# A change to a kernel

A Trainium2 kernel in Tile. Each change is traced through the code before it is run; then its result is given, and at the end why.

## The inputs

From the reference program:

~~~python
D_MODEL = 1024
BATCH = 1
SEQ = 256
DEPTH = 2
N_A_LAYERS = DEPTH // 2
N_B_LAYERS = DEPTH - N_A_LAYERS
DN_HEADS = 8
DN_HEAD_K = 128
DN_HEAD_V = 128
DN_CONV = 4
DN_CHUNK = 64
DN_KEY_WIDTH = DN_HEADS * DN_HEAD_K
DN_VAL_WIDTH = DN_HEADS * DN_HEAD_V
DN_QKV_WIDTH = 2 * DN_KEY_WIDTH + DN_VAL_WIDTH
DN_IN_WIDTH = DN_QKV_WIDTH + DN_VAL_WIDTH + 2 * DN_HEADS
NSA_HEADS = 16
NSA_KV_GROUPS = 4
NSA_HEAD_DIM = 64
NSA_REP = NSA_HEADS // NSA_KV_GROUPS
NSA_WIDTH = NSA_HEADS * NSA_HEAD_DIM
N_BRANCH = 3
CMP_BLOCK = 32
CMP_STRIDE = 16
CMP_HIDDEN = 128
SEL_BLOCK = 64
SEL_TOPK = 16
WINDOW = 512
Q_BLOCK = 128
FORCED_SCORE = 1.0e4
NSA_IN_WIDTH = NSA_WIDTH + N_BRANCH * NSA_WIDTH + N_BRANCH * NSA_HEADS
SHARED_KV_WIDTH = N_BRANCH * 2 * NSA_KV_GROUPS * NSA_HEAD_DIM
ROPE_THETA = 10000.0
NORM_EPS = 1e-6
DEEPNORM_ALPHA = (2.0 * DEPTH) ** 0.25
DEEPNORM_BETA = (8.0 * DEPTH) ** -0.25
kernel_name = 'yoco_gdn_nsa_deepnorm_hybrid'
~~~

The reference program's inputs, by name, type and shape:

~~~text
x: float32 [1, 256, 1024]
a_w_in: float32 [1, 1024, 4112]
a_conv_w: float32 [1, 4, 3072]
a_a_log: float32 [1, 8]
a_dt_bias: float32 [1, 8]
a_norm_w: float32 [1, 128]
a_w_out: float32 [1, 1024, 1024]
a_ln_w: float32 [1, 1024]
a_ln_b: float32 [1, 1024]
s_w_kv: float32 [1024, 1536]
s_pe_k: float32 [32, 64]
s_pe_v: float32 [32, 64]
s_w1_k: float32 [32, 64, 128]
s_w2_k: float32 [128, 64]
s_w1_v: float32 [32, 64, 128]
s_w2_v: float32 [128, 64]
b_w_in: float32 [1, 1024, 4144]
b_w_out: float32 [1, 1024, 1024]
b_ln_w: float32 [1, 1024]
b_ln_b: float32 [1, 1024]
~~~

## The kernel

This version passes the check below. Parts that the changes do not touch are left out, as marked.

~~~python
import math
from contextlib import ExitStack
import numpy as np
import concourse.bass as bass
import concourse.tile as tile
from concourse import mybir
from concourse._compat import with_exitstack
F32 = mybir.dt.float32
F32R = mybir.dt.float32r
BF16 = mybir.dt.bfloat16
AF = mybir.ActivationFunctionType
ALU = mybir.AluOpType
AX = mybir.AxisListType
PSUM = bass.MemoryType.PSUM
P = 128
T = 256
D = 1024
NH = 8
SQRT2 = float((2.0 * 2) ** 0.25)
EPS = 1e-6
UNIT = 129 * 128
NRAW, NSPL, AHEAD, NPOOL, NWARM, FILL0 = 3, 8, 4, 320, 10, 8
NEG = -1e30
C_ID, C_TRI, C_SUF, C_M16, C_BLK, NCON_A = 0, 128, 256, 384, 512, 520
C_CM0, C_CM1, C_ROW, C_BD, C_ROPE, C_KC, NCON_B = 0, 272, 544, 548, 552, 1064, 1192
def make_consts():
    c = np.zeros((P, NCON_A), np.float32)
    p = np.arange(P)[:, None]
    f = np.arange(P)[None, :]
    c[:, C_ID:C_ID + P] = p == f
    c[:, C_TRI:C_TRI + P] = p <= f
# ... lines 32 to 46 left out
    def tab(pos):
        ang = pos.astype(np.float32)[:, None] * inv[None, :]
        co, si = np.cos(ang).astype(np.float32), np.sin(ang).astype(np.float32)
        return np.concatenate([co, co], 1), np.concatenate([-si, si], 1)
# ... lines 51 to 57 left out
    for i, a in enumerate((co, si)):
        a = np.concatenate([a.T, a.T], 0)
        c[:, C_KC + i * 64:C_KC + (i + 1) * 64] = np.tile(a, (1, 4))
    return ca, c
@with_exitstack
def trunk(ctx: ExitStack, tc: tile.TileContext, I: dict, out: bass.AP, dbg=None):
    nc = tc.nc
    V, S, G, PE = nc.vector, nc.scalar, nc.gpsimd, nc.tensor
    cp = ctx.enter_context(tc.tile_pool(name="cp", bufs=1))
    ring = ctx.enter_context(tc.tile_pool(name="ring", bufs=4))
    xp_ = ctx.enter_context(tc.tile_pool(name="xp", bufs=1))
    sm = ctx.enter_context(tc.tile_pool(name="sm", bufs=2))
    dr = ctx.enter_context(tc.tile_pool(name="dr", bufs=1, space=bass.MemoryType.DRAM))
    ph = ExitStack()
    pj = ph.enter_context(tc.tile_pool(name="pj", bufs=3, space=PSUM))
    pg = ph.enter_context(tc.tile_pool(name="pg", bufs=5, space=PSUM))
    b8 = ph.enter_context(tc.tile_pool(name="b8", bufs=7))
    b4 = ph.enter_context(tc.tile_pool(name="b4", bufs=3))
    wk = ph.enter_context(tc.tile_pool(name="wk", bufs=3))
    def big(name, shape, dt=F32):
        return b8.tile(shape, dt, tag="b8", name=name)
    def xtile(tag, name, dt=F32R, shape=(P, 8, T)):
        return xp_.tile(list(shape), dt, tag=tag, name=name)
    def bank(name):
        return pg.tile([P, 512], F32, tag="pg", name=name)
    def pjb(name):
        return pj.tile([P, 512], F32, tag="pj", name=name)
    def dump(name, ap):
        if dbg is not None and name in dbg:
            nc.sync.dma_start(dbg[name], ap)
    order = ([("wqkv", i) for i in range(24)] + [("wz", i) for i in range(8)] +
             [("wo", i) for i in range(8)] + [("skv", i) for i in range(4, 12)] +
             [("skv", i) for i in range(0, 4)] + [("bq", i) for i in range(4)] +
             [("w1", i) for i in range(4)] + [("bq", i) for i in range(4, 8)] +
             [("bz", i) for i in range(24)] + [("bo", i) for i in range(8)])
    index = {k: i for i, k in enumerate(order)}
    raws, splits = {}, {}
    state = {"l": 0, "s": 0}
    def load_to(n):
        while state["l"] < min(n, len(order)):
            k = order[state["l"]]
            t = ring.tile([P, 1024], F32, tag="raw", name=f"raw_{k[0]}_{k[1]}", bufs=NRAW)
            nc.sync.dma_start(t, I[k[0]][k[1]])
            raws[k] = t
            state["l"] += 1
    def split_to(n):
        while state["s"] < min(n, len(order)):
            load_to(state["s"] + NRAW)
            k = order[state["s"]]
            state["s"] += 1
            if k[0] == "w1":
                continue
            r = raws[k]
            h = ring.tile([P, 1024], F32R, tag="whi", name=f"hi_{k[0]}_{k[1]}", bufs=NSPL)
            l = ring.tile([P, 1024], F32R, tag="wlo", name=f"lo_{k[0]}_{k[1]}", bufs=NSPL)
            S.copy(h, r)
            for e, c in ((G, slice(0, NPOOL)), (V, slice(NPOOL, 1024))):
                e.tensor_tensor(l[:, c], r[:, c], h[:, c].bitcast(F32), op=ALU.subtract)
            splits[k] = (h, l)
    def get(k):
        split_to(index[k] + AHEAD)
        return raws[k] if k[0] == "w1" else splits[k]
    def fm_part(ps, k, half, ah, al_):
        wh, wl = get(k)
        wh = wh.rearrange("p (k f) -> p k f", k=8)
        wl = wl.rearrange("p (k f) -> p k f", k=8)
        for kt in range(4 * half, 4 * half + 4):
            PE.matmul(ps[:, 0:T], wh[:, kt, :], ah[:, kt, :], start=kt == 0, stop=False)
            PE.matmul(ps[:, 0:T], wh[:, kt, :], al_[:, kt, :], start=False, stop=False)
            PE.matmul(ps[:, 0:T], wl[:, kt, :], ah[:, kt, :], start=False, stop=kt == 7)
    def proj_fm(k, ah, al_, name):
        ps = pjb(name)
        for half in range(2):
            fm_part(ps, k, half, ah, al_)
        return ps
    def tm_part(ps, k, part, t, ah, al_):
        wh, wl = get(k)
        wh = wh.rearrange("p (k f) -> p k f", k=2)
        wl = wl.rearrange("p (k f) -> p k f", k=2)
        tt = slice(t * P, (t + 1) * P)
        for k4 in range(2):
            kt = part * 2 + k4
            PE.matmul(ps, ah[:, kt, tt], wh[:, k4, :], start=kt == 0, stop=False)
            PE.matmul(ps, al_[:, kt, tt], wh[:, k4, :], start=False, stop=False)
            PE.matmul(ps, ah[:, kt, tt], wl[:, k4, :], start=False, stop=kt == 7)
    fills = []
    def fill(n):
        for _ in range(n):
            if fills:
                fills.pop(0)()
    def add_tm(w, c, ts_, ah, al_, done):
        pst = {}
        def unit(part, t):
            if part == 0:
                pst[t] = pjb(f"p{w}{c}{t}")
            tm_part(pst[t], (w, 4 * c + part), part, t, ah, al_)
            if part == 3:
                done(c, t, pst[t])
        for part in range(4):
            for t in ts_:
                fills.append(lambda part=part, t=t: unit(part, t))
    xT = xtile("x1", "xT", F32)
    wba = cp.tile([P, 8, 16], F32, name="wba")
    nc.scalar.dma_start(wba, I["wba"])
# ... lines 162 to 164 left out
    al = cp.tile([P, 2, NH], F32, name="al")
    nc.scalar.dma_start(al, I["al"].partition_broadcast(P))
    con = cp.tile([P, NCON_A], F32, name="con")
    nc.gpsimd.dma_start(con, I["ca"])
    cw = cp.tile([P, 24, 4], F32, name="cw")
    nc.gpsimd.dma_start(cw, I["cw"])
    load_to(2)
    nw = cp.tile([P, 1], F32, name="nw")
    nc.gpsimd.dma_start(nw, I["nw"])
    ident = con[:, C_ID:C_ID + P]
    tri = con[:, C_TRI:C_TRI + P]
    ones = cp.tile([P, 1], F32, name="ones")
    V.memset(ones, 1.0)
    mhalf = cp.tile([P, 16], F32, name="mhalf")
    G.memset(mhalf, -0.5)
    phalf = cp.tile([P, 16], F32, name="phalf")
    G.memset(phalf, 0.5)
    xh = xtile("xh", "xh")
    xl = xtile("xl", "xl")
    for q in range(4):
        c = slice(2 * q, 2 * q + 2)
        S.copy(xh[:, c, :], xT[:, c, :])
        V.tensor_tensor(xl[:, c, :], xT[:, c, :], xh[:, c, :].bitcast(F32), op=ALU.subtract)
    gps = bank("gps")
    warm = wk.tile([P, 512], BF16, tag="dg", name="warm", bufs=2)
    V.memset(warm, 0.0)
    wps = pjb("warm")
    for _ in range(NWARM):
        PE.matmul(wps, warm[:, 0:P], warm, start=True, stop=True)
    for kt in range(8):
        PE.matmul(gps[0:16, T:2 * T], wba[:, kt, :], xT[:, kt, :], start=kt == 0, stop=kt == 7)
    split_to(2)
    ba = wk.tile([16, T], F32, tag="sq", name="ba", bufs=2)
    V.tensor_copy(ba, gps[0:16, T:2 * T])
    for t in range(2):
        PE.transpose(gps[:, t * 16:(t + 1) * 16], ba[:, t * P:(t + 1) * P], ident[0:16, 0:16])
    lg = gps[:, 0:32].rearrange("p (t a h) -> p t a h", t=2, a=2)
    ea = cp.tile([P, NH], F32, name="ea")
    S.activation(ea, al[:, 0, :], AF.Exp)
    beta = cp.tile([P, 2, NH], F32, name="beta")
# ... lines 205 to 207 left out
    s_ = cp.tile([P, 2, NH], F32, name="s_")
    V.tensor_tensor(s_, lg[:, :, 1, :], al[:, 1:2, :].to_broadcast([P, 2, NH]), op=ALU.add)
    na = cp.tile([P, 2, NH], F32, name="na")
    V.tensor_scalar(na, s_, -1.0, None, op0=ALU.mult)
    V.tensor_tensor(na, na, s_, op=ALU.min)
    e_ = cp.tile([P, 2, NH], F32, name="e_")
    S.activation(e_, na, AF.Exp)
    y_ = cp.tile([P, 2, NH], F32, name="y_")
    V.tensor_scalar_add(y_, e_, 2.0)
    V.reciprocal(y_, y_)
    V.tensor_tensor(y_, y_, e_, op=ALU.mult)
    y2 = cp.tile([P, 2, NH], F32, name="y2")
    V.tensor_tensor(y2, y_, y_, op=ALU.mult)
    po = cp.tile([P, 2, NH], F32, name="po")
    V.tensor_scalar(po, y2, 1.0 / 17.0, None, op0=ALU.mult)
    for k in (15, 13, 11, 9, 7, 5, 3):
        V.scalar_tensor_tensor(po, po, 1.0 / k, y2, op0=ALU.add, op1=ALU.mult)
    V.scalar_tensor_tensor(po, po, 1.0, y_, op0=ALU.add, op1=ALU.mult)
    V.tensor_scalar(s_, s_, 0.0, None, op0=ALU.max)
    V.scalar_tensor_tensor(po, po, 2.0, s_, op0=ALU.mult, op1=ALU.add)
    g = cp.tile([P, 2, NH], F32, name="g")
    for t in range(2):
# ... lines 230 to 233 left out
    gc = cp.tile([P, 24], F32, name="gc")
    def decay():
# ... lines 236 to 238 left out
        for q in range(2):
            hs = slice(4 * q, 4 * q + 4)
            rows = [bank(f"gr{q}{t}") for t in range(2)]
            for t in range(2):
                for h in range(4):
                    u = t * NH + 4 * q + h
                    PE.transpose(rows[t][:, h * P:(h + 1) * P], gc[:, u:u + 1].to_broadcast([P, P]), ident)
            r3 = [r.rearrange("p (h i) -> p h i", h=4) for r in rows]
            def col(o):
                return gc[:, o + 4 * q:o + 4 * q + 4, None].to_broadcast([P, 4, P])
            V.tensor_tensor(E1[:, hs, 0:P], r3[0], col(0), op=ALU.subtract)
            V.tensor_tensor(E1[:, hs, P:T], r3[1], col(16), op=ALU.add)
            V.tensor_tensor(E2[:, hs, :], r3[1], col(8), op=ALU.subtract)
            for e in (E1[:, hs, 0:P], E2[:, hs, :]):
                G.affine_select(e, e, pattern=[[0, 4], [1, P]], base=0, channel_multiplier=-1,
                                compare_op=ALU.is_ge, fill=NEG)
        for q in range(2):
            hs = slice(4 * q, 4 * q + 4)
# ... lines 257 to 259 left out
    E2 = b4.tile([P, NH, P], F32, tag="b4", name="E2")
    def conv_silu(ps, hd, dst=None):
        y = wk.tile([P, T], F32, tag="cv", name=f"cv{hd}", bufs=6)
        xs = wk.tile([P, T], F32, tag="xs", name=f"xs{hd}", bufs=3)
        S.copy(xs, ps[:, 0:T])
        S.activation(y, ps[:, 0:T], AF.Copy, scale=cw[:, hd, 3:4])
        for i in (2, 1, 0):
            s = 3 - i
            V.scalar_tensor_tensor(y[:, s:], xs[:, 0:T - s], cw[:, hd, i:i + 1], y[:, s:],
                                   op0=ALU.mult, op1=ALU.add)
        S.activation(y if dst is None else dst, y, AF.Silu)
        return y
    kf = big("kf", [P, NH, T])
    MT1 = big("MT1", [P, NH, T])
    MT2 = b4.tile([P, NH, P], F32, tag="b4", name="MT2")
    AT1, AT2 = E1, E2
    ssk = cp.tile([P, NH, 2], F32, name="ssk")
    sb = cp.tile([P, NH, 2], F32, name="sb")
    nk = cp.tile([P, NH, 2], F32, name="nk")
    scrM = dr.tile([2 * NH * UNIT], F32, name="scrM")
    scrX = dr.tile([2, P, 256], F32, name="scrX")
    def diag_ap(t):
        return bass.AP(tensor=t.tensor, offset=t.offset, ap=[[16 * 128 + 16, 128], [128, 16], [1, 16]])
    def post_k(h):
# ... lines 284 to 286 left out
        for t in range(2):
            dg = wk.tile([P, P], F32, tag="dg", name=f"dg{h}{t}", bufs=2)
            V.tensor_tensor_reduce(out=dg, in0=kk[:, t * T:t * T + P], in1=ident, scale=1.0, scalar=0.0,
                                   op0=ALU.mult, op1=ALU.add, accum_out=ssk[:, h, t:t + 1])
        V.tensor_scalar_add(ssk[:, h, :], ssk[:, h, :], EPS)
        G.tensor_tensor(nk[:, h, :], ssk[:, h, :], phalf[:, 0:2], op=ALU.pow)
# ... lines 293 to 297 left out
        if h % 4 == 3:
            for t in range(2):
                src = MT1[:, h - 3:h + 1, 0:P] if t == 0 else MT2[:, h - 3:h + 1, :]
                d = bass.AP(tensor=scrM.tensor, offset=scrM.offset + (t * NH + h - 3) * UNIT,
                            ap=[[128, 128], [UNIT, 4], [1, 128]])
# ... lines 303 to 305 left out
    def post_v(h):
        vt = bank(f"vt{h}")
        for t in range(2):
            PE.transpose(vt[:, t * P:(t + 1) * P], vfs[h][:, t * P:(t + 1) * P], ident)
        for t in range(2):
            S.activation(Vt[:, t, h, :], vt[:, t * P:(t + 1) * P], AF.Copy, scale=nk[:, h, t:t + 1])
    for h in range(NH):
        ps = proj_fm(("wqkv", 2 * h), xh, xl, f"pv{h}")
# ... lines 314 to 318 left out
        ps = proj_fm(("wqkv", 2 * h + 1), xh, xl, f"pk{h}")
# ... lines 320 to 322 left out
    ya = wk.tile([P, 2, 16, 16], F32, tag="Y", name="ya", bufs=4)
    yb = wk.tile([P, 2, 16, 16], F32, tag="Y", name="yb", bufs=4)
# ... lines 325 to 328 left out
    Xc = wk.tile([P, 2, 16, 16], F32, tag="Y", name="Xc", bufs=4)
    X = [None, None]
# ... lines 331 to 349 left out
    def inv_expand(t):
        X[t] = big(f"X{t}", [P, 2, NH, P])
        for m in range(2):
            xo = X[t][:, m].rearrange("p u (b i) -> p u b i", b=8)
            V.tensor_tensor(xo, Xc[:, m, t * 8:(t + 1) * 8, None, :].to_broadcast([P, 8, 8, 16]),
                            blk[:, None, :, None].to_broadcast([P, 8, 8, 16]), op=ALU.mult)
        Ms[t] = b4.tile([P, NH, P], F32, tag="b4", name=f"Ms{t}")
        G.tensor_tensor(Ms[t], MT1[:, :, 0:P] if t == 0 else MT2, m16, op=ALU.mult)
    def inv_y16(t, q):
        yp = bank(f"yp{t}{q}")
        for h in range(4):
            PE.matmul(yp[:, h * P:(h + 1) * P], Ms[t][:, 4 * q + h, :], X[t][:, 0, 4 * q + h, :],
                      start=True, stop=True)
        Ys[t, q] = wk.tile([P, 4, P], F32, tag="Y", name=f"Y{t}{q}", bufs=4)
        S.copy(Ys[t, q].rearrange("p a b -> p (a b)"), yp)
    def inv_x16(t, q):
        Y = Ys[t, q]
        x1p = bank(f"x1p{t}{q}")
        x2p = bank(f"x2p{t}{q}")
        for h in range(4):
            PE.matmul(x1p[:, h * P:(h + 1) * P], X[t][:, 1, 4 * q + h, :], Y[:, h, :], start=True, stop=True)
            PE.matmul(x2p[:, h * P:(h + 1) * P], Y[:, h, :], X[t][:, 1, 4 * q + h, :], start=True, stop=True)
        for m, pp in ((0, x1p), (1, x2p)):
            xx = X[t][:, m, 4 * q:4 * q + 4, :].rearrange("p a b -> p (a b)")
            V.tensor_tensor(xx, xx, pp, op=ALU.subtract)
    def inv_y32(t):
        yp = bank(f"y32{t}")
        for h in range(NH):
            for b in range(2):
                l_, h_ = slice(64 * b, 64 * b + 32), slice(64 * b + 32, 64 * b + 64)
                M_ = MT1[l_, h, h_] if t == 0 else MT2[l_, h, h_]
                PE.matmul(yp[h_, h * 32:(h + 1) * 32], M_, X[t][l_, 0, h, l_], start=True, stop=True)
        Ys[t, 2] = wk.tile([P, NH, 32], F32, tag="Y", name=f"Y32{t}", bufs=4)
        for b in range(2):
            h_ = slice(64 * b + 32, 64 * b + 64)
            S.copy(Ys[t, 2][h_].rearrange("p a b -> p (a b)"), yp[h_, 0:256])
    def inv_x32(t):
        Y = Ys[t, 2]
# ... lines 388 to 398 left out
    def inv_y64(t):
        yp = bank(f"y64{t}")
        for h in range(NH):
            M_ = MT1[lo, h, hi] if t == 0 else MT2[lo, h, hi]
            PE.matmul(yp[hi, h * 64:(h + 1) * 64], M_, X[t][lo, 0, h, lo], start=True, stop=True)
        Ys[t, 3] = wk.tile([P, NH, 64], F32, tag="Y", name=f"Y64{t}", bufs=4)
        S.copy(Ys[t, 3][hi].rearrange("p a b -> p (a b)"), yp[hi, :])
    def inv_x64(t):
        xp = bank(f"x64{t}")
        for h in range(NH):
            PE.matmul(xp[lo, h * 64:(h + 1) * 64], Ys[t, 3][hi, h, :], X[t][hi, 1, h, hi], start=True, stop=True)
        V.tensor_scalar(X[t][lo, 1, :, hi], xp[lo, :].rearrange("p (a b) -> p a b", a=8), -1.0, None, op0=ALU.mult)
    sqp = cps
    qfs = {}
    def post_q(h):
        qf = qfs[h]
        sq = wk.tile([P, T], F32, tag="sq", name=f"sq{h}", bufs=2)
        S.activation(sq, qf, AF.Square)
        qk = bank(f"qk{h}")
        PE.matmul(qk[:, 0:T], kf[:, h, 0:P], qf, start=True, stop=True)
        PE.matmul(qk[:, T:T + P], kf[:, h, P:T], qf[:, P:T], start=True, stop=True)
        for t in range(2):
            PE.matmul(sqp[:, 32 + t * 8 + h:33 + t * 8 + h], sq[:, t * P:(t + 1) * P], ones, start=True, stop=True)
        V.scalar_tensor_tensor(AT1[:, h, :], qk[:, 0:T], sb[:, h, 0:1], E1[:, h, :], op0=ALU.mult, op1=ALU.mult)
        V.scalar_tensor_tensor(AT2[:, h, :], qk[:, T:T + P], sb[:, h, 1:2], E2[:, h, :],
                               op0=ALU.mult, op1=ALU.mult)
# ... lines 425 to 430 left out
        ps = proj_fm(("wqkv", 16 + h), xh, xl, f"pq{h}")
# ... lines 432 to 443 left out
    def z_done(c, t, ps):
        S.activation(zs[:, t, c * 512:(c + 1) * 512], ps, AF.Silu)
    for c in range(2):
        add_tm("wz", c, (0, 1), xh, xl, z_done)
    lnp = {}
    def load_ln(nm, t):
        lnp[nm] = t
        nc.gpsimd.dma_start(t, I[nm].partition_broadcast(P))
    Z1 = Vt
    ops = {}
    def s_z1(q):
        zp = bank(f"z1p{q}")
        for h in range(4):
            PE.matmul(zp[:, h * P:(h + 1) * P], X[0][:, 1, 4 * q + h, :], Vt[:, 0, 4 * q + h, :],
                      start=True, stop=True)
        S.copy(Z1[:, 0, 4 * q:4 * q + 4, :].rearrange("p a b -> p (a b)"), zp)
    def s_lp(q):
        lp = bank(f"lp{q}")
        for h in range(4):
            PE.matmul(lp[:, h * P:(h + 1) * P], MT1[:, 4 * q + h, P:T], Z1[:, 0, 4 * q + h, :], start=True, stop=True)
        v2 = Vt[:, 1, 4 * q:4 * q + 4, :].rearrange("p a b -> p (a b)")
        V.tensor_tensor(v2, v2, lp, op=ALU.subtract)
    def s_z2(q):
        zp = bank(f"z2p{q}")
        for h in range(4):
            PE.matmul(zp[:, h * P:(h + 1) * P], X[1][:, 1, 4 * q + h, :], Vt[:, 1, 4 * q + h, :],
                      start=True, stop=True)
        S.copy(Z1[:, 1, 4 * q:4 * q + 4, :].rearrange("p a b -> p (a b)"), zp)
    def s_o1(q):
        op = ops[0, q] = bank(f"o1{q}")
        for h in range(4):
            PE.matmul(op[:, h * P:(h + 1) * P], AT1[:, 4 * q + h, 0:P], Z1[:, 0, 4 * q + h, :], start=True, stop=True)
    def s_o2(q):
        op = ops[1, q] = bank(f"o2{q}")
        for h in range(4):
            c = slice(h * P, (h + 1) * P)
            PE.matmul(op[:, c], AT1[:, 4 * q + h, P:T], Z1[:, 0, 4 * q + h, :], start=True, stop=False)
            PE.matmul(op[:, c], AT2[:, 4 * q + h, :], Z1[:, 1, 4 * q + h, :], start=False, stop=True)
    rr, ogs = {}, {}
    epsq = cp.tile([P, 2, NH], F32, name="epsq")
    def rms(t, q):
        sq = wk.tile([P, 4, P], F32, tag="Y", name=f"osq{t}{q}", bufs=4)
        S.activation(sq.rearrange("p a b -> p (a b)"), ops[t, q], AF.Square)
        ms = sm.tile([P, 4], F32, tag="ms", name=f"ms{t}{q}")
        V.tensor_reduce(ms, sq, axis=AX.X, op=ALU.add)
        V.scalar_tensor_tensor(ms, ms, 1.0 / 128, epsq[:, t, 4 * q:4 * q + 4], op0=ALU.mult, op1=ALU.add)
        rr[t, q] = sm.tile([P, 4], F32, tag="r", name=f"r{t}{q}", bufs=4)
        G.tensor_tensor(rr[t, q], ms, mhalf[:, 0:4], op=ALU.pow)
    def gate(t, q):
        og = ogs[t, q] = wk.tile([P, 4, P], F32, tag="Y", name=f"og{t}{q}", bufs=4)
        for h in range(4):
            c = (4 * q + h) * P
            V.scalar_tensor_tensor(og[:, h, :], ops[t, q][:, h * P:(h + 1) * P], rr[t, q][:, h:h + 1],
                                   zs[:, t, c:c + P], op0=ALU.mult, op1=ALU.mult)
    def out_t(t, q):
        tp = bank(f"otp{t}{q}")
        for h in range(4):
            PE.transpose(tp[:, h * P:(h + 1) * P], ogs[t, q][:, h, :], ident)
        oh = oTh[:, 4 * q:4 * q + 4, t * P:(t + 1) * P]
        tp3 = tp.rearrange("p (a b) -> p a b", a=4)
        S.activation(oh, tp3, AF.Copy, scale=nw)
        V.scalar_tensor_tensor(oTl[:, 4 * q:4 * q + 4, t * P:(t + 1) * P], tp3, nw, oh.bitcast(F32),
                               op0=ALU.mult, op1=ALU.subtract)
    fill(1)
    post_q(NH - 1)
    V.tensor_scalar(epsq, sqp[:, 32:48].rearrange("p (t h) -> p t h", t=2), EPS, EPS * 128,
                    op0=ALU.add, op1=ALU.mult)
    inv_x64(0)
    inv_y64(1)
    fill(1)
    s_z1(0)
    s_z1(1)
    inv_x64(1)
    fill(1)
    s_lp(0)
    s_lp(1)
    s_o1(0)
    fill(2)
    s_z2(0)
    s_z2(1)
    rms(0, 0)
    fill(2)
    s_o2(0)
    rms(1, 0)
    fill(2)
    gate(0, 0)
    gate(1, 0)
    s_o1(1)
    rms(0, 1)
    fill(2)
    oTh = big("oTh", [P, 8, T], F32R)
    oTl = big("oTl", [P, 8, T], F32R)
    out_t(0, 0)
    s_o2(1)
    rms(1, 1)
    fill(2)
    out_t(1, 0)
    fill(4)
    xt_ = big("xtok", [P, 2, D])
    nc.scalar.dma_start(xt_, I["xtok"])
    lna = big("lna", [P, 2, D])
    load_ln("alw", lna[:, 0, :])
    load_ln("alb", lna[:, 1, :])
    gate(0, 1)
    gate(1, 1)
    dump("Z", Z1)
    def residual_ln(pst, xin, t, w, b, dst):
        st = sm.tile([P, 2, 6], F32, tag="st", name=f"st_{w}{t}")
        for c in range(2):
            cc = slice(c * 512, (c + 1) * 512)
            V.scalar_tensor_tensor(dst[:, cc], xin[:, cc], SQRT2, pst[c], op0=ALU.mult, op1=ALU.add)
            V.bn_stats(st[:, c, :], dst[:, cc])
        mv = sm.tile([P, 2], F32, tag="mv", name=f"mv_{w}{t}")
        V.bn_aggr(mv, st.rearrange("p a b -> p (a b)"))
        V.tensor_scalar_add(mv[:, 1:2], mv[:, 1:2], EPS)
        G.tensor_tensor(mv[:, 1:2], mv[:, 1:2], mhalf[:, 0:1], op=ALU.pow)
        for c in range(2):
            cc = slice(c * 512, (c + 1) * 512)
            V.scalar_tensor_tensor(dst[:, cc], dst[:, cc], mv[:, 0:1], lnp[w][:, cc], op0=ALU.subtract, op1=ALU.mult)
            V.scalar_tensor_tensor(dst[:, cc], dst[:, cc], mv[:, 1:2], lnp[b][:, cc], op0=ALU.mult, op1=ALU.add)
    def transpose_split(src, t, q, dh, dl, nb):
        tp = nb(f"tp_{dh.name}{t}{q}")
        for h in range(4):
            PE.transpose(tp[:, h * P:(h + 1) * P], src(4 * q + h), ident)
        tp3 = tp[:, 0:512].rearrange("p (a b) -> p a b", a=4)
        oh = dh[:, 4 * q:4 * q + 4, t * P:(t + 1) * P]
        S.copy(oh, tp3)
        V.tensor_tensor(dl[:, 4 * q:4 * q + 4, t * P:(t + 1) * P], tp3, oh.bitcast(F32), op=ALU.subtract)
    x1 = xtile("x1", "x1", F32, (P, 2, D))
    x1h = xtile("xh", "x1h")
    x1l = xtile("xl", "x1l")
    po_ = {}
    def o_done(c, t, ps):
        po_[t, c] = ps
        if c == 1:
            residual_ln([po_[t, 0], po_[t, 1]], xt_[:, t, :], t, "alw", "alb", x1[:, t, :])
    for t in range(2):
        for c in range(2):
            add_tm("wo", c, (t,), oTh, oTl, o_done)
    fill(2)
    out_t(0, 1)
    out_t(1, 1)
    fill(2)
    fill(12)
    for q in range(2):
        transpose_split(lambda k: x1[:, 0, k * P:(k + 1) * P], 0, q, x1h, x1l, bank)
    dump("x1", x1)
    ph.close()
    ph = ctx.enter_context(ExitStack())
    pj = ph.enter_context(tc.tile_pool(name="pjb", bufs=2, space=PSUM))
    ps_ = ph.enter_context(tc.tile_pool(name="ps", bufs=2, space=PSUM))
    pt_ = ph.enter_context(tc.tile_pool(name="pt", bufs=1, space=PSUM))
    b8 = ph.enter_context(tc.tile_pool(name="b8b", bufs=2))
    wk = ph.enter_context(tc.tile_pool(name="wkb", bufs=2))
    cb = wk.tile([P, NCON_B], F32, name="cb", bufs=1)
    nc.gpsimd.dma_start(cb, I["cb"])
    w2 = wk.tile([P, 320], F32, name="w2", bufs=1)
    nc.gpsimd.dma_start(w2, I["w2"])
    wg = wk.tile([P, 8, P], F32, tag="zz0", name="wg", bufs=1)
    G.memset(wg[:, :, 48:P], 0.0)
    nc.gpsimd.dma_start(wg[:, :, 0:48], I["bg"])
    def sbank(name):
        return ps_.tile([P, 2, 512], F32, tag="s", name=name)
    def tbank(name):
        return pt_.tile([P, 512], F32, tag="t", name=name)
    def obank(name):
        return pt_.tile([P, 512], F32, tag="o", name=name)
    def rope(src, n, t, which, name):
# ... lines 612 to 614 left out
        A = wk.tile([P, n, 64], F32, tag="ra", name=f"ra{name}", bufs=6)
        B = wk.tile([P, n, 64], F32, tag="ra", name=f"rb{name}", bufs=6)
        V.tensor_tensor(A, s3, co[:, None, :].to_broadcast([P, n, 64]), op=ALU.mult)
        V.tensor_tensor(B[:, :, 0:32], s3[:, :, 32:64], si[:, None, 0:32].to_broadcast([P, n, 32]), op=ALU.mult)
        V.tensor_tensor(B[:, :, 32:64], s3[:, :, 0:32], si[:, None, 32:64].to_broadcast([P, n, 32]), op=ALU.mult)
        G.tensor_tensor(A, A, B, op=ALU.add)
        res = []
        for q in range(n // 4):
            HL = wk.tile([P, 4, 2, 64], F32R, tag="hl", name=f"hl{name}{q}", bufs=3)
            a4 = A[:, 4 * q:4 * q + 4, :]
            S.copy(HL[:, :, 0, :], a4)
            V.tensor_tensor(HL[:, :, 1, :], a4, HL[:, :, 0, :].bitcast(F32), op=ALU.subtract)
            res.append(HL.rearrange("p a b d -> p a (b d)").bitcast(F32))
        return res
    kh = wk.tile([P, 4, 528], F32R, name="kh", bufs=1)
    kl = wk.tile([P, 4, 528], F32R, name="kl", bufs=1)
    vt_ = wk.tile([P, 2, 2, 4, 65], F32, name="vtok", bufs=1)
# ... lines 632 to 635 left out
    def kv_done(c, t, ps):
        kind = c - 1
        S.copy(vt_[:, kind, t, :, 0:64], ps[:, 256:512].rearrange("p (a d) -> p a d", d=64))
        HL, = rope(ps[:, 0:256], 4, t, 2, f"k{kind}{t}")
        kq.append((kind, t, HL))
    def k_post():
        kind, t, HL = kq.pop(0)
        tp = tbank(f"ktp{kind}{t}")
        for g_ in range(4):
            PE.transpose(tp[:, g_ * P:(g_ + 1) * P], HL[:, g_, :], ident)
        tp3 = tp.rearrange("p (a b) -> p a b", a=4)
        c0 = t * 272 + kind * P
        c = slice(c0, c0 + P)
        S.copy(kh[0:64, :, c], tp3[0:64])
        V.tensor_copy(kh[64:128, :, c], tp3[0:64])
        S.copy(kl[0:64, :, c], tp3[64:128])
        V.tensor_copy(kl[64:128, :, c], tp3[64:128])
    for t in range(2):
        for c in (1, 2):
            add_tm("skv", c, (t,), x1h, x1l, kv_done)
    fill(6)
    for q in range(2):
        transpose_split(lambda k: x1[:, 1, k * P:(k + 1) * P], 1, q, x1h, x1l, tbank if q else obank)
    k_post()
    fill(4)
    k_post()
    fill(4)
    k_post()
    fill(2)
    C2 = wk.tile([P, 2, 8, 5, 16], F32, tag="zz3", name="C2", bufs=1)
    G.memset(C2[:, :, :, 4, :], 0.0)
    for a, nm in enumerate(("pek", "pev")):
        pe_ = sm.tile([P, 16], F32, tag="pe", name=nm)
        nc.gpsimd.dma_start(pe_, I[nm])
        for m in range(2):
            G.tensor_copy(C2[:, a, :, 4, m], pe_[:, m * 8:(m + 1) * 8])
    for a in range(2):
        for gp in range(2):
            ps = proj_fm(("skv", 2 * a + gp), x1h, x1l, f"pc{a}{gp}")
            pv = ps[:, 0:T].rearrange("p (n m c) -> p m n c", n=16, m=8, c=2)
            for g2 in range(2):
                src = pv[64 * g2:64 * g2 + 64]
                S.copy(C2[0:64, a, :, 2 * gp + g2, :], src[:, :, :, 0])
                V.tensor_copy(C2[64:128, a, :, 2 * gp + g2, :], src[:, :, :, 1])
            if kq:
                k_post()
    hid = wk.tile([P, 2, 4, 16], F32, name="hid", bufs=1)
    G.memset(hid, 0.0)
    vbd = wk.tile([32, 4, 2, 65], F32, name="vbd", bufs=1)
    bd = cb[0:32, C_BD:C_BD + 2]
    def compress(a):
        w1 = [get(("w1", 2 * a + n0)).rearrange("p (m h) -> p m h", m=8) for n0 in range(2)]
        hp = tbank(f"hp{a}") if a else obank(f"hp{a}")
        for m in range(16):
            n0 = m // 8
            PE.matmul(hp[:, 0:75], w1[n0][:, m % 8, :], C2[:, a, m % 8, :, n0:n0 + 15], start=m == 0, stop=m == 15)
        hb = sm.tile([P, 1], F32, tag="hb", name=f"hb{a}")
        V.tensor_copy(hb, hp[:, 60:61])
        S.activation(hid[:, a, :, 0:15], hp[:, 0:60].rearrange("p (g n) -> p g n", g=4), AF.Silu, bias=hb)
    def compressed_k():
        kcp = obank("kcp")
        hk = hid[:, 0].rearrange("p g n -> p (g n)")
        PE.matmul(kcp[:, 0:64], w2[:, 0:128], hk, start=True, stop=True)
        PE.matmul(kcp[:, 64:128], w2[:, 128:256], hk, start=True, stop=True)
        kc = sm.tile([P, 64], F32, tag="kc", name="kc")
        kc2 = sm.tile([P, 64], F32, tag="kc2", name="kc2")
        V.tensor_tensor(kc, kcp[:, 0:64], cb[:, C_KC:C_KC + 64], op=ALU.mult)
        V.tensor_tensor(kc2, kcp[:, 64:128], cb[:, C_KC + 64:C_KC + 128], op=ALU.mult)
        V.tensor_tensor(kc, kc, kc2, op=ALU.add)
        kc3 = kc.rearrange("p (g n) -> p g n", g=4)
        S.copy(kh[:, :, 256:272], kc3)
        V.tensor_tensor(kl[:, :, 256:272], kc3, kh[:, :, 256:272].bitcast(F32), op=ALU.subtract)
    def compressed_v():
        vcp = tbank("vcp")
        for g_ in range(4):
            hr = sm.tile([P, 2, 16], F32, tag="hr", name=f"hr{g_}")
            G.tensor_copy(hr, hid[:, 1, g_:g_ + 1, :].to_broadcast([P, 2, 16]))
            PE.matmul(vcp[0:32, g_ * 64:(g_ + 1) * 64], hr.rearrange("p a b -> p (a b)"), w2[:, 256:320],
                      start=True, stop=True)
        for g_ in range(4):
            V.tensor_tensor(vbd[:, g_, :, 0:64], vcp[0:32, None, g_ * 64:(g_ + 1) * 64].to_broadcast([32, 2, 64]),
                            bd[:, :, None].to_broadcast([32, 2, 64]), op=ALU.mult)
        G.tensor_copy(vbd[:, :, :, 64], bd[:, None, :].to_broadcast([32, 4, 2]))
    qT = [b8.tile([P, 8, T], F32R, tag="b8", name=f"qT{i}") for i in range(2)]
    qq = []
    def q_done(c, t, ps):
        for q, HL in enumerate(rope(ps, 8, t, 0, f"q{c}{t}")):
            qq.append((c, t, q, HL))
    def q_post():
        c, t, q, HL = qq.pop(0)
        tp = tbank(f"qtp{c}{t}{q}")
        for h in range(4):
            PE.transpose(tp[:, h * P:(h + 1) * P], HL[:, h, :], ident)
        S.copy(qT[c][:, 4 * q:4 * q + 4, t * P:(t + 1) * P], tp.rearrange("p (a b) -> p a b", a=4))
    zz = {}
    def bz_done(c, t, ps):
        i = 2 * t + c // 3
        if i not in zz:
            zz[i] = wk.tile([P, 1536], F32, tag=f"zz{i}", name=f"zz{i}", bufs=1)
        th = wk.tile([P, 512], F32, tag="ra", name=f"th{c}{t}", bufs=6)
        S.activation(th, ps, AF.Tanh, scale=0.5)
        V.scalar_tensor_tensor(zz[i][:, (c % 3) * 512:(c % 3 + 1) * 512], th, 1.0, ps, op0=ALU.add, op1=ALU.mult)
    def zview(t, c0, n):
        i, o = c0 // 1536, c0 % 1536
        return zz[2 * t + i][:, o:o + n]
    add_tm("bq", 0, (0, 1), x1h, x1l, q_done)
    fill(4)
    compress(0)
    fill(2)
    compress(1)
    compressed_k()
    fill(2)
    compressed_v()
    add_tm("bq", 1, (0, 1), x1h, x1l, q_done)
    for i in range(4):
        fill(2)
        q_post()
    for c in range(6):
        add_tm("bz", c, (0, 1), x1h, x1l, bz_done)
    for i in range(4):
        fill(1)
        q_post()
    wgh = wk.tile([P, 8, P], F32R, tag="zz2", name="wgh", bufs=1)
    wgl = wk.tile([P, 8, P], F32R, tag="zz1", name="wgl", bufs=1)
    S.copy(wgh, wg)
    V.tensor_tensor(wgl, wg, wgh.bitcast(F32), op=ALU.subtract)
    gt = cp.tile([P, 2, 48], F32, name="gt")
    gp = obank("gp")
    for kt in range(8):
        PE.matmul(gp[:, 0:T], wgh[:, kt, :], x1h[:, kt, :], start=kt == 0, stop=False)
        PE.matmul(gp[:, 0:T], wgh[:, kt, :], x1l[:, kt, :], start=False, stop=False)
        PE.matmul(gp[:, 0:T], wgl[:, kt, :], x1h[:, kt, :], start=False, stop=kt == 7)
    gf = sm.tile([48, T], F32, tag="gf", name="gf", bufs=1)
    V.tensor_copy(gf, gp[0:48, 0:T])
    fill(1)
    gq = tbank("gq")
    for t in range(2):
        PE.transpose(gq[:, t * 48:(t + 1) * 48], gf[:, t * P:(t + 1) * P], ident[0:48, 0:48])
    g2 = gt.rearrange("p t c -> p (t c)")
    S.activation(g2, gq[:, 0:96], AF.Exp, scale=-1.0)
    V.tensor_scalar(g2, g2, 1.0, 2.0, op0=ALU.add, op1=ALU.mult)
    V.reciprocal(g2, g2)
    g0 = gt[:, 0, :].rearrange("p (h b) -> p h b", b=3)[:, :, 0]
    V.tensor_scalar(g0, g0, cb[:, C_ROW:C_ROW + 1], None, op0=ALU.mult)
    units = []
    for g_ in range(4):
        units += [(0, 4 * g_ + 2 * i) for i in range(2)]
        units += [(1, 4 * g_ + i) for i in range(4)]
    U = {}
    def scores(u):
        t, h = u
        sp = sbank(f"s{t}{h}")
        for j in range(2):
            hh = h + j if t == 0 else h
            lq = qT[hh // 8][:, hh % 8, t * P:(t + 1) * P]
            n = 272 if t == 0 or j == 0 else 256
            c0 = 272 if t == 1 and j == 1 else 0
            for i, kk in enumerate((kh, kl)):
                PE.matmul(sp[:, j, 0:n], lq, kk[:, hh // 4, c0:c0 + n], start=i == 0, stop=i == 1)
        U[u] = [sp]
    def softmax(u):
        t, h = u
        sp = U[u][0]
        cm = cb[:, C_CM0:C_CM0 + 272] if t == 0 else cb[:, C_CM1:C_CM1 + 272]
        if t == 0:
            V.tensor_tensor(sp[:, :, 0:272], sp[:, :, 0:272], cm[:, None, :].to_broadcast([P, 2, 272]), op=ALU.add)
        else:
            V.tensor_tensor(sp[:, 1, 0:256], sp[:, 1, 0:256], cm[:, 0:256], op=ALU.add)
            V.tensor_tensor(sp[:, 0, 256:272], sp[:, 0, 256:272], cm[:, 256:272], op=ALU.add)
        mx = sm.tile([P, 6], F32, tag="mx", name=f"mx{t}{h}", bufs=4)
        pt = wk.tile([P, 2, 2, P], F32, tag="hl", name=f"pt{t}{h}", bufs=3)
        Pc = U[u + ("c",)]
        s4 = sp[:, :, 0:256].rearrange("p j (b k) -> p j b k", b=2)
        if t == 0:
            V.tensor_reduce(mx[:, 0:4].rearrange("p (j b) -> p j b", j=2), s4, axis=AX.X, op=ALU.max, negate=True)
            V.tensor_reduce(mx[:, 4:6], sp[:, :, 256:272], axis=AX.X, op=ALU.max, negate=True)
            for j in range(2):
                for b in range(2):
                    S.activation(pt[:, j, b, :], s4[:, j, b, :], AF.Exp, bias=mx[:, 2 * j + b:2 * j + b + 1])
                S.activation(Pc[:, j, :], sp[:, j, 256:272], AF.Exp, bias=mx[:, 4 + j:5 + j])
        else:
            V.tensor_reduce(mx[:, 0:2], s4.rearrange("p j b k -> p b j k"), axis=AX.XY, op=ALU.max, negate=True)
            V.tensor_reduce(mx[:, 4:5], sp[:, 0, 256:272], axis=AX.X, op=ALU.max, negate=True)
            for b in range(2):
                S.activation(pt[:, :, b, :], s4[:, :, b, :], AF.Exp, bias=mx[:, b:b + 1])
            S.activation(Pc[:, h % 2, :], sp[:, 0, 256:272], AF.Exp, bias=mx[:, 4:5])
        U[u].append(pt)
    def transposes(u):
        t, h = u
        pt = U[u][1]
        tp = tbank(f"ptp{t}{h}")
        for j in range(2):
            for b in range(2):
                PE.transpose(tp[:, (2 * j + b) * P:(2 * j + b + 1) * P], pt[:, j, b, :], ident)
        PT = wk.tile([P, 2, 2, P], F32, tag="ra", name=f"PT{t}{h}", bufs=6)
        (S.copy if U["n"] % 2 else V.tensor_copy)(PT.rearrange("p a b c -> p (a b c)"), tp)
        U["n"] += 1
        U[u].append(PT)
    def readout(t, h):
        g_ = h // 4
        last = U[(t, h) if t == 0 else (t, h + 1)][0]
        PE.transpose(last[0:32, 1, 272:400], U[t, h, "c"].rearrange("p a b -> p (a b)"), ident)
        PcT = wk.tile([32, P], F32, tag="PcT", name=f"PcT{t}{h}", bufs=2)
        S.copy(PcT, last[0:32, 1, 272:400])
        op = obank(f"op{t}{h}")
        o3 = op[:, 0:390].rearrange("p (r b d) -> p r b d", r=2, b=3)
        for r in range(2):
            PT = U[0, h][2] if t == 0 else U[1, h + r][2]
            for b in range(2):
                if t == 0:
                    PE.matmul(o3[:, r, 1 + b, :], PT[:, r, b, :], vt_[:, b, 0, g_, :], start=True, stop=True)
                else:
                    for j in range(2):
                        PE.matmul(o3[:, r, 1 + b, :], PT[:, j, b, :], vt_[:, b, j, g_, :], start=j == 0, stop=j == 1)
        PE.matmul(o3[:, :, 0, :], PcT, vbd[:, g_, :, :], start=True, stop=True)
        rc = sm.tile([P, 2, 3], F32, tag="rc", name=f"rc{t}{h}")
        V.reciprocal(rc, o3[:, :, :, 64])
        V.tensor_tensor(rc, rc, gt[:, t, h * 3:h * 3 + 6].rearrange("p (r b) -> p r b", b=3), op=ALU.mult)
        W = wk.tile([P, 2, 3, 64], F32, tag="W", name=f"W{t}{h}", bufs=2)
        for r in range(2):
            G.tensor_tensor(W[:, r], zview(t, (h + r) * 192, 192).rearrange("p (b d) -> p b d", b=3),
                            rc[:, r, :, None].to_broadcast([P, 3, 64]), op=ALU.mult)
        V.tensor_tensor(W, W, o3[:, :, :, 0:64], op=ALU.mult)
        o_ = zview(t, h * 192, 128).rearrange("p (r d) -> p r d", r=2)
        G.tensor_tensor(o_, W[:, :, 0, :], W[:, :, 1, :], op=ALU.add)
        G.tensor_tensor(o_, o_, W[:, :, 2, :], op=ALU.add)
    U["n"] = 0
    for t in range(2):
        for h in range(0, 16, 2):
            U[t, h, "c"] = None
    def start(u):
        t, h = u
        if t == 0 or h % 2 == 0:
            U[t, h, "c"] = wk.tile([P, 2, 16], F32, tag="Pc", name=f"Pc{t}{h}", bufs=4)
        elif t == 1:
            U[t, h, "c"] = U[t, h - 1, "c"]
        scores(u)
    bTh = xtile("xh", "bTh")
    bTl = xtile("xl", "bTl")
    pb_ = {}
    lnw, lnb = (b8.tile([P, D], F32, tag="b8", name=nm) for nm in ("blw", "blb"))
    def bo_done(c, t, ps):
        pb_[t, c] = ps
        if c == 1:
            residual_ln([pb_[t, 0], pb_[t, 1]], x1[:, t, :], t, "blw", "blb", x1[:, t, :])
            nc.sync.dma_start(out[t * P:(t + 1) * P, :], x1[:, t, :])
    def merge(t):
        for q in range(2):
            transpose_split(lambda k: zview(t, k * 384, 128), t, q, bTh, bTl, tbank if q else obank)
        for c in range(2):
            add_tm("bo", c, (t,), bTh, bTl, bo_done)
    fill(FILL0)
    n = len(units)
    for i in range(n + 2):
        if i < n:
            start(units[i])
            fill(1)
        if 1 <= i <= n:
            transposes(units[i - 1])
        if i < n:
            softmax(units[i])
        if i >= 2:
            t, h = units[i - 2]
            if t == 0:
                readout(t, h)
            elif h % 2:
                readout(t, h - 1)
        if i == n - 2:
            fill(len(fills))
            merge(0)
        fill(1)
    load_ln("blw", lnw)
    load_ln("blb", lnb)
    fill(len(fills))
    merge(1)
    fill(len(fills))
def _fm(w, cols, n):
    a = w[:, cols].reshape(8, P, n, P)
    return np.ascontiguousarray(a.transpose(2, 1, 0, 3)).reshape(n, P, 1024)
def _tm(w, cols, n):
    a = w[:, cols].reshape(4, 2, P, n, 512)
    return np.ascontiguousarray(a.transpose(3, 0, 2, 1, 4)).reshape(4 * n, P, 1024)
def layout(inp):
    A = {k: np.asarray(v) for k, v in inp.items()}
    x = A["x"][0]
# ... lines 921 to 935 left out
    o["alw"], o["alb"] = A["a_ln_w"][0], A["a_ln_b"][0]
    o["blw"], o["blb"] = A["b_ln_w"][0], A["b_ln_b"][0]
    kv = A["s_w_kv"]
    o["skv"] = np.concatenate([_fm(kv, r(512), 4), _tm(kv, r(512, 1536), 2)])
# ... lines 940 to 951 left out
    o["bg"] = b[:, gcols].reshape(8, P, 48).transpose(1, 0, 2)
    o["bo"] = _tm(A["b_w_out"][0], r(1024), 2)
    o["ca"], o["cb"] = make_consts()
    return {k: np.ascontiguousarray(v) for k, v in o.items()}
def kernel(**inputs):
# ... lines 957 to 961 left out
    for name, a in layout(inputs).items():
        arrays[f"in_{name}"] = a
        aps[name] = nc.dram_tensor(f"in_{name}", a.shape, mybir.dt.from_np(a.dtype), kind="ExternalInput").ap()
    out = nc.dram_tensor("out_0", (T, D), F32, kind="ExternalOutput").ap()
# ... lines 966 to 970 left out
~~~

## The check

Each version is built for the chip and then run in the instruction-level simulator with its race detector on. The run must end, and the outputs must be finite and agree with the reference within bounds. A version can fail by a data race, a semaphore race, a deadlock, NaN or inf, wrong values, a read of memory that it has not written, or a refusal by the build. The simulator fills memory that was never written with NaN and refuses most reads of bytes that still belong to an earlier tile. Tile gives a tile its slot at its first write; tiles of one tag take their slots in the order in which the code first writes them, while other ready work may be reordered; a deadlock over slots is found when the kernel is built.

## Change 1, to the kernel above

~~~diff
--- before.py
+++ after.py
@@ -19,7 +19,10 @@
 SQRT2 = float((2.0 * 2) ** 0.25)
 EPS = 1e-6
 UNIT = 129 * 128
-NRAW, NSPL, AHEAD, NPOOL, NWARM, FILL0 = 3, 8, 4, 320, 10, 8
+NRAW, NSPL, AHEAD, NPOOL, NWARM = 3, 8, 4, 320, 10
+UNITS = "001101101101101101011111"
+FA = [5, 2] + [1] * 24
+FB = [3, 2] + [1] * 24
 NEG = -1e30
 C_ID, C_TRI, C_SUF, C_M16, C_BLK, NCON_A = 0, 128, 256, 384, 512, 520
 C_CM0, C_CM1, C_ROW, C_BD, C_ROPE, C_KC, NCON_B = 0, 272, 544, 548, 552, 1064, 1192
@@ -732,6 +735,7 @@
         i = 2 * t + c // 3
         if i not in zz:
             zz[i] = wk.tile([P, 1536], F32, tag=f"zz{i}", name=f"zz{i}", bufs=1)
+        zdone.add((c, t))
         th = wk.tile([P, 512], F32, tag="ra", name=f"th{c}{t}", bufs=6)
         S.activation(th, ps, AF.Tanh, scale=0.5)
         V.scalar_tensor_tensor(zz[i][:, (c % 3) * 512:(c % 3 + 1) * 512], th, 1.0, ps, op0=ALU.add, op1=ALU.mult)
@@ -752,6 +756,10 @@
         q_post()
     for c in range(6):
         add_tm("bz", c, (0, 1), x1h, x1l, bz_done)
+    zdone = set()
+    def need_z(t, cols):
+        while not all((c, t) in zdone for c in range(-(-cols // 512))):
+            fill(1)
     for i in range(4):
         fill(1)
         q_post()
@@ -777,14 +785,14 @@
     V.reciprocal(g2, g2)
     g0 = gt[:, 0, :].rearrange("p (h b) -> p h b", b=3)[:, :, 0]
     V.tensor_scalar(g0, g0, cb[:, C_ROW:C_ROW + 1], None, op0=ALU.mult)
-    units = []
-    for g_ in range(4):
-        units += [(0, 4 * g_ + 2 * i) for i in range(2)]
-        units += [(1, 4 * g_ + i) for i in range(4)]
-    U = {}
+    order0 = [(0, h) for h in range(0, 16, 2)]
+    order1 = [(1, h) for h in range(16)]
+    units = [order0.pop(0) if k == "0" else order1.pop(0) for k in UNITS]
+    S_, PT_, PTT, PC, PCT = {}, {}, {}, {}, {}
+    cnt = {"n": 0}
     def scores(u):
         t, h = u
-        sp = sbank(f"s{t}{h}")
+        sp = S_[u] = sbank(f"s{t}{h}")
         for j in range(2):
             hh = h + j if t == 0 else h
             lq = qT[hh // 8][:, hh % 8, t * P:(t + 1) * P]
@@ -792,10 +800,9 @@
             c0 = 272 if t == 1 and j == 1 else 0
             for i, kk in enumerate((kh, kl)):
                 PE.matmul(sp[:, j, 0:n], lq, kk[:, hh // 4, c0:c0 + n], start=i == 0, stop=i == 1)
-        U[u] = [sp]
     def softmax(u):
         t, h = u
-        sp = U[u][0]
+        sp = S_[u]
         cm = cb[:, C_CM0:C_CM0 + 272] if t == 0 else cb[:, C_CM1:C_CM1 + 272]
         if t == 0:
             V.tensor_tensor(sp[:, :, 0:272], sp[:, :, 0:272], cm[:, None, :].to_broadcast([P, 2, 272]), op=ALU.add)
@@ -803,8 +810,10 @@
             V.tensor_tensor(sp[:, 1, 0:256], sp[:, 1, 0:256], cm[:, 0:256], op=ALU.add)
             V.tensor_tensor(sp[:, 0, 256:272], sp[:, 0, 256:272], cm[:, 256:272], op=ALU.add)
         mx = sm.tile([P, 6], F32, tag="mx", name=f"mx{t}{h}", bufs=4)
-        pt = wk.tile([P, 2, 2, P], F32, tag="hl", name=f"pt{t}{h}", bufs=3)
-        Pc = U[u + ("c",)]
+        pt = PT_[u] = wk.tile([P, 2, 2, P], F32, tag="hl", name=f"pt{t}{h}", bufs=3)
+        if t == 0 or h % 2 == 0:
+            PC[t, h] = wk.tile([P, 2, 16], F32, tag="Pc", name=f"Pc{t}{h}", bufs=4)
+        Pc = PC[t, h - h % 2]
         s4 = sp[:, :, 0:256].rearrange("p j (b k) -> p j b k", b=2)
         if t == 0:
             V.tensor_reduce(mx[:, 0:4].rearrange("p (j b) -> p j b", j=2), s4, axis=AX.X, op=ALU.max, negate=True)
@@ -819,35 +828,36 @@
             for b in range(2):
                 S.activation(pt[:, :, b, :], s4[:, :, b, :], AF.Exp, bias=mx[:, b:b + 1])
             S.activation(Pc[:, h % 2, :], sp[:, 0, 256:272], AF.Exp, bias=mx[:, 4:5])
-        U[u].append(pt)
     def transposes(u):
         t, h = u
-        pt = U[u][1]
+        pt = PT_[u]
         tp = tbank(f"ptp{t}{h}")
         for j in range(2):
             for b in range(2):
                 PE.transpose(tp[:, (2 * j + b) * P:(2 * j + b + 1) * P], pt[:, j, b, :], ident)
-        PT = wk.tile([P, 2, 2, P], F32, tag="ra", name=f"PT{t}{h}", bufs=6)
-        (S.copy if U["n"] % 2 else V.tensor_copy)(PT.rearrange("p a b c -> p (a b c)"), tp)
-        U["n"] += 1
-        U[u].append(PT)
+        PT = PTT[u] = wk.tile([P, 2, 2, P], F32, tag="ra", name=f"PT{t}{h}", bufs=6)
+        (S.copy if cnt["n"] % 2 else V.tensor_copy)(PT.rearrange("p a b c -> p (a b c)"), tp)
+        cnt["n"] += 1
+        if t == 0 or h % 2:
+            h -= h % 2
+            c = S_[u][0:32, 1, 272:400]
+            PE.transpose(c, PC[t, h].rearrange("p a b -> p (a b)"), ident)
+            PCT[t, h] = wk.tile([32, P], F32, tag="PcT", name=f"PcT{t}{h}", bufs=2)
+            S.copy(PCT[t, h], c)
     def readout(t, h):
         g_ = h // 4
-        last = U[(t, h) if t == 0 else (t, h + 1)][0]
-        PE.transpose(last[0:32, 1, 272:400], U[t, h, "c"].rearrange("p a b -> p (a b)"), ident)
-        PcT = wk.tile([32, P], F32, tag="PcT", name=f"PcT{t}{h}", bufs=2)
-        S.copy(PcT, last[0:32, 1, 272:400])
+        need_z(t, (h + 2) * 192)
         op = obank(f"op{t}{h}")
         o3 = op[:, 0:390].rearrange("p (r b d) -> p r b d", r=2, b=3)
         for r in range(2):
-            PT = U[0, h][2] if t == 0 else U[1, h + r][2]
+            PT = PTT[0, h] if t == 0 else PTT[1, h + r]
             for b in range(2):
                 if t == 0:
                     PE.matmul(o3[:, r, 1 + b, :], PT[:, r, b, :], vt_[:, b, 0, g_, :], start=True, stop=True)
                 else:
                     for j in range(2):
                         PE.matmul(o3[:, r, 1 + b, :], PT[:, j, b, :], vt_[:, b, j, g_, :], start=j == 0, stop=j == 1)
-        PE.matmul(o3[:, :, 0, :], PcT, vbd[:, g_, :, :], start=True, stop=True)
+        PE.matmul(o3[:, :, 0, :], PCT[t, h], vbd[:, g_, :, :], start=True, stop=True)
         rc = sm.tile([P, 2, 3], F32, tag="rc", name=f"rc{t}{h}")
         V.reciprocal(rc, o3[:, :, :, 64])
         V.tensor_tensor(rc, rc, gt[:, t, h * 3:h * 3 + 6].rearrange("p (r b) -> p r b", b=3), op=ALU.mult)
@@ -859,56 +869,66 @@
         o_ = zview(t, h * 192, 128).rearrange("p (r d) -> p r d", r=2)
         G.tensor_tensor(o_, W[:, :, 0, :], W[:, :, 1, :], op=ALU.add)
         G.tensor_tensor(o_, o_, W[:, :, 2, :], op=ALU.add)
-    U["n"] = 0
-    for t in range(2):
-        for h in range(0, 16, 2):
-            U[t, h, "c"] = None
-    def start(u):
-        t, h = u
-        if t == 0 or h % 2 == 0:
-            U[t, h, "c"] = wk.tile([P, 2, 16], F32, tag="Pc", name=f"Pc{t}{h}", bufs=4)
-        elif t == 1:
-            U[t, h, "c"] = U[t, h - 1, "c"]
-        scores(u)
-    bTh = xtile("xh", "bTh")
-    bTl = xtile("xl", "bTl")
+    bT = []
     pb_ = {}
-    lnw, lnb = (b8.tile([P, D], F32, tag="b8", name=nm) for nm in ("blw", "blb"))
-    def bo_done(c, t, ps):
-        pb_[t, c] = ps
-        if c == 1:
+    def merge(t, k0, n, nb):
+        tp = nb(f"tp_b{t}{k0}")
+        for k in range(n):
+            PE.transpose(tp[:, k * P:(k + 1) * P], zview(t, (k0 + k) * 384, 128), ident)
+        tp3 = tp[:, 0:n * P].rearrange("p (a b) -> p a b", a=n)
+        oh = bT[0][:, k0:k0 + n, t * P:(t + 1) * P]
+        S.copy(oh, tp3)
+        V.tensor_tensor(bT[1][:, k0:k0 + n, t * P:(t + 1) * P], tp3, oh.bitcast(F32), op=ALU.subtract)
+    def bo_unit(t, c, part):
+        if part == 0:
+            pb_[t, c] = pjb(f"pbo{c}{t}")
+        tm_part(pb_[t, c], ("bo", 4 * c + part), part, t, *bT)
+        if part == 3 and c == 1:
             residual_ln([pb_[t, 0], pb_[t, 1]], x1[:, t, :], t, "blw", "blb", x1[:, t, :])
             nc.sync.dma_start(out[t * P:(t + 1) * P, :], x1[:, t, :])
-    def merge(t):
-        for q in range(2):
-            transpose_split(lambda k: zview(t, k * 384, 128), t, q, bTh, bTl, tbank if q else obank)
-        for c in range(2):
-            add_tm("bo", c, (t,), bTh, bTl, bo_done)
-    fill(FILL0)
+    def add_bo(t, pairs):
+        for c, part in pairs:
+            fills.append(lambda c=c, part=part: bo_unit(t, c, part))
+    ready = []
+    def advance():
+        if cnt["t0"] == 8:
+            cnt["t0"] = 0
+            cnt["bo"] = 1
+            while fills:
+                fill(1)
+            bT.extend((xtile("xh", "bTh"), xtile("xl", "bTl")))
+            split_to(len(order))
+            for nm in ("blw", "blb"):
+                load_ln(nm, ring.tile([P, D], F32, tag="raw", name=nm, bufs=NRAW))
+            fills.append(lambda: merge(0, 0, 4, tbank))
+            fills.append(lambda: merge(0, 4, 4, obank))
+            add_bo(0, [(c, part) for c in range(2) for part in range(4)])
+        while cnt["bo"] and ready:
+            g_ = ready.pop(0)
+            fills.append(lambda: merge(1, 2 * g_, 2, obank))
+            add_bo(1, [(0, g_), (1, g_)])
+    cnt.update(t0=0, bo=0)
     n = len(units)
     for i in range(n + 2):
+        fill(FA[i])
         if i < n:
-            start(units[i])
-            fill(1)
+            scores(units[i])
+        fill(FB[i])
         if 1 <= i <= n:
             transposes(units[i - 1])
         if i < n:
             softmax(units[i])
         if i >= 2:
             t, h = units[i - 2]
-            if t == 0:
-                readout(t, h)
-            elif h % 2:
-                readout(t, h - 1)
-        if i == n - 2:
-            fill(len(fills))
-            merge(0)
+            if t == 0 or h % 2:
+                readout(t, h - h % 2)
+                if t == 0:
+                    cnt["t0"] += 1
+                elif h % 4 == 3:
+                    ready.append(h // 4)
+                advance()
+    while fills:
         fill(1)
-    load_ln("blw", lnw)
-    load_ln("blb", lnb)
-    fill(len(fills))
-    merge(1)
-    fill(len(fills))
 def _fm(w, cols, n):
     a = w[:, cols].reshape(8, P, n, P)
     return np.ascontiguousarray(a.transpose(2, 1, 0, 3)).reshape(n, P, 1024)
~~~

### Trace

1. The diff in order.
   - Constants: FILL0 goes; the string UNITS and the fill counts FA and FB arrive.
   - bz_done, need_z: a Python set `zdone` and a loop that drains fills until the gate columns exist.
   - Unit order: taken from UNITS; dictionaries S_, PT_, PTT, PC, PCT replace U.
   - softmax: the "Pc" tile (4 slots) is now made here.
   - transposes: the transpose of Pc into `S_[u][0:32, 1, 272:400]` and the "PcT" copy (2 slots) move here from readout.
   - readout: calls need_z and reads PCT.
   - merge: takes k0, n and a bank function; bT is made late on tags "xh"/"xl" (1 slot each).
   - bo_unit, add_bo, advance: output projection units on "pj" banks (2); blw and blb move from "b8" to "raw" slots (3).
   - Main loop: FA and FB fills, the counter t0, the list ready, calls of advance, a final drain.

2. Unit order. UNITS "001101101101101101011111" has 24 characters, with zeros at 0, 1, 4, 7, 10, 13, 16, 18: eight zeros and sixteen ones, so both pops come out exactly. Index 6 is (1,3), 12 is (1,7), 17 is (1,10), 18 is (0,14), 19 is (1,11), 23 is (1,15). FA and FB have 2 + 24 = 26 entries and the loop makes n + 2 = 26 trips, so FA[25] exists.

3. Is `zdone` bound before bz_done uses it? bz_done runs only from fills; `zdone = set()` follows the add_tm calls, which only append. The next `fill(1)` comes after it. The name is bound in time.

4. Can need_z spin with empty fills? The bz list has 6 × 8 = 48 units, and all earlier fills were drained (bq 1: four times fill(2) = 8). The largest request is `need_z(t, 3072)`, chunks 0 to 5, all among those units. A readout for h = 0 needs 384 columns, chunk 0. The loop ends.

5. Score banks. Tag "s" has 2 slots of two banks. At trip i, scores(i) needs the slot of unit i-2. The last use of that tile is now in transposes(i-2), done at trip i-1: `PE.transpose(c, ...)` and `S.copy(PCT[t, h], c)`. Columns 272:400 of half 1 are outside the score columns (n at most 272) and are written by the transpose before the copy. This shortens the lifetime compared with the earlier placement in readout.

6. Pc halves. For (1, h) even, softmax makes the tile and writes half 0; for odd h it writes half 1 through `PC[t, h - h % 2]`. With (1,10) at 17, (0,14) at 18 and (1,11) at 19, at most three Pc tiles are open against 4 slots. The transpose happens only after the odd unit, when both halves are written; for t = 0 both j are written at once.

7. PT and PcT. PT of (1,10) is written at trip 18, of (0,14) at 19, of (1,11) at 20, and the pair is read at 21; one more from unit 20 appears at 21. Four of six "ra" slots are held, leaving room for a transient `th`. PcT of unit i-1 is written in trip i before readout of unit i-2 reads its own: two live, 2 slots.

8. Gate buffers zz. Tag "zz0" held wg, "zz2" wgh, "zz1" wgl, "zz3" C2. Before the loop 5 bz units have run; chunk 0 ends at unit 7, within FA[0] = 5, after wgh, wgl and the gp matmuls are issued. First writes therefore come after the last readers of the old tiles in code order.

9. When does advance open the output projection? t0 reaches 8 at the readout of (0,14), index 18, trip i = 20. Until then `cnt["bo"]` is 0, so `while cnt["bo"] and ready:` does nothing. Meanwhile `ready.append(h // 4)` runs for (1,3), index 6, at trip 8, appending 0, and for (1,7), index 12, at trip 14, appending 1. (1,11) comes only at trip 21. So at trip 20 ready is [0, 1].

10. At trip 20 the fills are drained, bT gets two new tiles, merge(0,0,4), merge(0,4,4) and eight t = 0 units are appended. Then the while loop takes two turns in one call. Turn one: g_ = 0, append `lambda: merge(1, 2 * g_, 2, obank)`, then `add_bo(1, [(0, g_), (1, g_)])`. Turn two: g_ = 1, the same again. Nothing pops fills between the turns.

11. Is g_ bound per turn? add_bo evaluates its list at once, and its inner lambda carries `c=c, part=part`, so units (0,0), (1,0), (0,1), (1,1) are right. The merge lambda has no default argument. g_ is a local of advance, assigned by `g_ = ready.pop(0)`, so both lambdas of this call share one cell, which holds 1 when they run. Both call merge(1, 2, 2, obank). merge(1, 0, 2, obank) never runs.

12. Which bytes are missing? merge(1, 0, 2) would write `bT[0][:, 0:2, 128:256]` and the same of bT[1]. merge(0, ...) writes only columns 0:128; the other t = 1 merges write rows 2:4, 4:6 and 6:8. Trips 21 and 25 each pop a single value in a fresh call, so groups 2 and 3 are right. No line writes rows 0 and 1 for t = 1.

13. Who reads them? bo_unit(1, 0, 0) calls tm_part with part 0, t 1: kt = 0, 1, `ah[:, kt, tt]` with tt = 128:256. These bytes are in the slot of tag "xh", where x1h lay. The new tile owns the slot but has not written them, so the matmul reads bytes that still hold the earlier tile's data. bo_unit(1, 1, 0) does the same. This does not depend on the schedule.

14. Remaining places. Banks "pj": t = 0 chunks 0 and 1 take both, residual_ln frees them, then t = 1 holds both to the end with all bz units gone. All eight bo splits fit 8 "whi"/"wlo" slots; bz weights are finished. blw and blb use 2 of 3 "raw" slots with the same [P, 1024] fp32 size, after the last split is issued. Accumulation parts run 0, 1, 2, 3 per bank, and start falls on kt 0. None of these stops the build. The left-out lines (rope, kernel and others) do not bear on this.

15. Ranking. The certain fault is the late-bound g_: a stationary operand read whose bytes the new bTh and bTl never received. The simulator refuses most reads of bytes that still belong to an earlier tile, so the run should stop there before any comparison of values. Wrong values would be the second choice if the old bytes were let through. The expected outcome is a failing read of unwritten tile data.

Verdict before the run: it reads memory that it has not written, or goes out of bounds (chance of passing: 3 in 100).

### Result

The version read memory that it had not written, or went out of bounds.

~~~text
RuntimeError: Attempt to read data for sbuf tensor bTh_4281 (id: 607) accessed memory that's potentially conflicting with
  - x1h_2033 (line 83, id: 255)
~~~

## Trying a fix

Step 11 found this fault: the refused read of bTh_4281, over bytes last held by x1h_2033, is the read by bo_unit of rows 0 and 1 for t = 1. The repair must give each queued merge its own group number.

~~~diff
--- before.py
+++ after.py
@@ -906,5 +906,5 @@
         while cnt["bo"] and ready:
             g_ = ready.pop(0)
-            fills.append(lambda: merge(1, 2 * g_, 2, obank))
+            fills.append(lambda g_=g_: merge(1, 2 * g_, 2, obank))
             add_bo(1, [(0, g_), (1, g_)])
     cnt.update(t0=0, bo=0)
~~~

The default argument fixes g_ when each lambda is made, so merge(1, 0, 2, obank) and merge(1, 2, 2, obank) both run, each ahead of the units that read their rows. All eight rows of both halves are then written before use. No tile, slot or instruction count grows; the same number of merges runs. What remains is a second fault hidden behind the stop, such as a slot order on the obank or pj banks or a late race, which the trace did not find. Chance of passing: 88 in 100.

The patched version passed the check.

The run confirms that binding `g_` per lambda cures the fault: both early t = 1 merges now run ahead of the units that read their rows. No order is added and no part of the change is given up. The printed code shows no second place to mend, since the two `merge(0, ...)` lambdas carry constants and `add_bo` already binds c and part. The patched version was not run on a chip.

## Why change 1 failed

The rule is Python closure semantics: a lambda reads a local of its enclosing call when it runs, not when it is made. The earlier kernel was protected because it called `merge(1)` directly, which wrote all eight rows.

A chip (not run) would be harmed: by the code those bytes last held x1h and x1l, so output rows 128 to 255 would be computed from the wrong activations.

The trace in hindsight. The verdict was right and the cause is the real one. Steps 9 to 13 decided it and hold. Recounted, the trips 8, 14, 20, 21 and 25 hold.

Step 5 is too wide in "The last use of that tile is now in transposes(i-2)": that holds for t = 0 and for odd h, while for t = 1 with even h the last use is in softmax. Step 7 is false in "Four of six "ra" slots are held": (0,14) is read at trip 20, so at trip 21 only (1,10), (1,11) and (1,12) are live, three. Step 8 is false in "chunk 0 ends at unit 7" for t = 1, whose last part is unit 8; zz2 is written there, still within FA[0].

No verdict step rested on left-out lines. The pass of the patched version settles that step 14's banks, splits and "raw" slots raise no failure in the check.

To carry over. When work is deferred through lambdas appended in a loop, check that every name a lambda reads, if it can be rebound before the lambda runs, is fixed when the lambda is made, by a default argument or as a parameter of a helper call, and find a trip where the loop takes two turns before the queue is drained; then list which rows of the shared tile the queued calls really write.
